# A change to a kernel

A Trainium2 kernel in Tile for eight cores. Each change is traced through the code before it is run; then its result is given, and at the end why.

## The inputs

From the reference program:

~~~python
D_MODEL = 1024
BATCH = 1
SEQ = 2048
DEPTH = 1
CHUNK = 64
N_META = 16
META_PAD = CHUNK - N_META
MIX_WIDTH = D_MODEL
SWA_WIDTH = MIX_WIDTH // 2
GLA_WIDTH = MIX_WIDTH - SWA_WIDTH
SWA_HEAD_DIM = 64
SWA_Q_HEADS = SWA_WIDTH // SWA_HEAD_DIM
SWA_KV_HEADS = 2
SWA_GROUP = SWA_Q_HEADS // SWA_KV_HEADS
WINDOW = 128
WINDOW_CHUNKS = WINDOW // CHUNK
GLA_HEADS = 4
GLA_V_DIM = GLA_WIDTH // GLA_HEADS
GLA_K_DIM = GLA_V_DIM // 2
GLA_GATE_RANK = 16
GLA_GATE_NORMALIZER = 16.0
D_FF = -(-8 * D_MODEL // (3 * 256)) * 256
RMS_EPS = 1e-6
NEG_INF = -1e30
IN_SPLITS = (
    SWA_Q_HEADS * SWA_HEAD_DIM,
    SWA_KV_HEADS * SWA_HEAD_DIM,
    SWA_KV_HEADS * SWA_HEAD_DIM,
    GLA_HEADS * GLA_K_DIM,
    GLA_HEADS * GLA_K_DIM,
    GLA_HEADS * GLA_V_DIM,
    GLA_WIDTH,
    GLA_GATE_RANK,
)
IN_WIDTH = sum(IN_SPLITS)
kernel_name = "hymba_gla_swa_sink_hybrid"
_drawn_inputs = setup_float32
def setup_float32(seed: int = 0) -> dict:
    key = jax.random.key(0)
    ks = jax.random.split(key, 16)
    f32 = jnp.float32
    nrm = lambda k, shape, s: jax.random.normal(k, shape, f32) * s
    return {
        "x": nrm(ks[0], (BATCH, SEQ, D_MODEL), 1.0),
        "meta_tokens": nrm(ks[1], (N_META, D_MODEL), 1.0),
        "norm1_w": 1.0 + nrm(ks[2], (DEPTH, D_MODEL), 0.01),
        "w_in": nrm(ks[3], (DEPTH, D_MODEL, IN_WIDTH), D_MODEL ** -0.5),
        "gla_gate_w2": nrm(ks[4], (DEPTH, GLA_GATE_RANK, GLA_HEADS * GLA_K_DIM), GLA_GATE_RANK ** -0.5),
        "gla_gate_b": nrm(ks[5], (DEPTH, GLA_HEADS * GLA_K_DIM), 0.1),
        "gla_norm_w": 1.0 + nrm(ks[6], (DEPTH, GLA_V_DIM), 0.01),
        "swa_sinks": nrm(ks[7], (DEPTH, SWA_Q_HEADS), 0.5),
        "w_out": nrm(ks[8], (DEPTH, MIX_WIDTH, D_MODEL), MIX_WIDTH ** -0.5),
        "norm2_w": 1.0 + nrm(ks[9], (DEPTH, D_MODEL), 0.01),
        "w_gate": nrm(ks[10], (DEPTH, D_MODEL, D_FF), D_MODEL ** -0.5),
        "w_up": nrm(ks[11], (DEPTH, D_MODEL, D_FF), D_MODEL ** -0.5),
        "w_down": nrm(ks[12], (DEPTH, D_FF, D_MODEL), D_FF ** -0.5),
        "final_norm_w": 1.0 + nrm(ks[13], (D_MODEL,), 0.01),
    }
def setup_float32(seed=0):
    import zlib
    import numpy as np
    out = dict(_drawn_inputs(seed))
    spreads = {}
    factors = {'norm1_w': 6.058,
     'gla_gate_b': 2.77,
     'gla_norm_w': 8.0,
     'swa_sinks': 8.0,
     'norm2_w': 8.0,
     'final_norm_w': 5.49}
    for name, (base, spread) in spreads.items():
        noise = np.random.default_rng([zlib.crc32(name.encode()), seed]).standard_normal(out[name].shape)
        drawn = base * np.exp(spread * noise) if base else spread * noise
        out[name] = __import__('jax').numpy.asarray(drawn.astype(out[name].dtype))
    for name, factor in factors.items():
        out[name] = (out[name] * factor).astype(out[name].dtype)
    return out
def setup_inputs():
    return {k: jnp.asarray(v).astype(jnp.bfloat16) for k, v in setup_float32(0).items()}
~~~

## The kernel

This version passes the check below. Lines that stand in the diff are not repeated here, as marked.

~~~python
import numpy as np
import ml_dtypes
import concourse.bass as bass
import concourse.tile as tile
from concourse import mybir
from concourse.libnrt import (
    PhysicalAddress,
    get_dma_mask_from_physical,
    logical_to_physical_core_id,
)
BF = mybir.dt.bfloat16
F32 = mybir.dt.float32
ACT = mybir.ActivationFunctionType
ALU = mybir.AluOpType
AX = mybir.AxisListType
ENG = mybir.EngineType
GROUPS = [list(range(8))]
EPS = 1e-6
NEG = -1e30
DFF = 2816
NFF = DFF // 128
NKV = 336
def input_shard_spec():
    return {}
def _tables():
    core = np.zeros((8, 80), np.float32)
    for r in range(8):
        core[r, 0] = NEG if r == 0 else 0.0
        core[r, 1] = 1.0 if r == 0 else 0.0
        for j in range(8):
            core[r, 8 + j] = 1.0 if j < r else 0.0
            for i in range(8):
                core[r, 16 + 8 * j + i] = 1.0 if j < i < r else 0.0
# ... lines 34 to 46 stand in the diff
    out = outs[0]
    x = ins["x"]
    w_in = ins["w_in"]
    core_np, const_np = _tables()
    core_d = nc.inline_tensor(core_np, name="core_tab")
    const_d = nc.inline_tensor(const_np, name="const_tab")
    from contextlib import ExitStack
    es = ExitStack()
    with es:
        cp = es.enter_context(tc.tile_pool(name="cp", bufs=1))
        wp = es.enter_context(tc.tile_pool(name="wp", bufs=1))
        wr = es.enter_context(tc.tile_pool(name="wr", bufs=6))
        sp = es.enter_context(tc.tile_pool(name="sp", bufs=2))
        pm = es.enter_context(tc.tile_pool(name="pm", bufs=5, space=bass.MemoryType.PSUM))
        pt = es.enter_context(tc.tile_pool(name="pt", bufs=3, space=bass.MemoryType.PSUM))
        p1 = tc.tile_pool(name="p1", bufs=1)
        ph1 = p1.__enter__()
        def mm_bank(shape, dt=F32):
            return pm.tile(shape, dt, name="mmb", tag="mmb")
        pid = nc.sync.partition_id()
        x0 = cp.tile([128, 2, 1024], BF, name="x0")
# ... lines 68 to 82 stand in the diff
        wC = wp.tile([128, 8, 1024], BF, name="wC", offset=20736)
# ... lines 84 to 107 stand in the diff
            nc.sync.dma_start(
                out=wo[:, 4 * i : 4 * i + 4, :], in_=wov[512 * i : 512 * i + 512, :].rearrange("(i p) c -> p i c", p=128)
            )
        GB = 2
        NB = NFF // GB
        wg_t, wu_t, wd_t = [], [], []
        gv_ = ins["w_gate"][0].rearrange("(k p) c -> p k c", p=128)
        uv_ = ins["w_up"][0].rearrange("(k p) c -> p k c", p=128)
        for b in range(NB):
            for nm, lst, src in (("wg", wg_t, gv_), ("wu", wu_t, uv_)):
                t = wr.tile([128, 8, GB * 128], BF, name=f"{nm}{b}", tag=nm)
                nc.sync.dma_start(out=t[:], in_=src[:, :, b * GB * 128 : (b + 1) * GB * 128])
                lst.append(t)
        dv_ = ins["w_down"][0].rearrange("(k p) c -> p k c", p=128)
        for b in range(NB):
            t = wp.tile([128, GB, 1024], BF, name=f"wd{b}", offset=4096 * b)
            nc.sync.dma_start(out=t[:], in_=dv_[:, b * GB : (b + 1) * GB, :])
            wd_t.append(t)
        ident = const[:, 0:128]
        mstr = const[:, 128:256]
        ones = const[:, 256:384]
        epst = cp.tile([128, 1], F32, name="epst")
# ... lines 130 to 189 stand in the diff
        nc.vector.tensor_copy(glrT[0:16, :], gp[0:16, 0:NKV])
        la = ph1.tile([128, 3, 256], BF, name="la")
        zb = mm_bank([128, 2, 256])
        zm = mm_bank([128, 2, 256])
        for tt in range(2):
            nc.tensor.matmul(zb[:, tt, :], glrT[:, 80 + 128 * tt : 208 + 128 * tt], w2a[:], start=True, stop=True)
        nc.tensor.matmul(zm[0:16, 0, :], glrT[:, 0:16], w2a[:], start=True, stop=True)
        def logsig(dst, z, np_, w):
            a = ph1.tile([128, 512], F32, name="lsa", tag="lsa")
# ... lines 199 to 207 stand in the diff
        sfm = mm_bank([128, 512])
        esx = ph1.tile([128, 3, 256], F32, name="esx")
        for tt in range(2):
            nc.tensor.matmul(sfx[:, tt, :], mstr, la[:, tt, :], start=True, stop=True)
        nc.tensor.matmul(sfm[0:16, 0:256], mstr[0:16, 0:16], la[0:16, 2, :], start=True, stop=True)
        for pr in range(2):
            for tt in range(2):
                nc.tensor.matmul(
                    sfm[:, 256 + 8 * pr : 264 + 8 * pr],
                    la[:, tt, 128 * pr : 128 * pr + 128],
                    const[:, 384 + 8 * tt : 392 + 8 * tt],
                    start=tt == 0,
                    stop=tt == 1,
                )
        nc.scalar.activation(esx[:, 0:2, :], sfx[:], ACT.Exp)
        nc.scalar.activation(esx[0:16, 2, :], sfm[0:16, 0:256], ACT.Exp)
        lg = ph1.tile([128, 2, 8], F32, name="lg")
        nc.vector.tensor_copy(lg[:], sfm[:, 256:272].rearrange("p (a b) -> p a b", a=2))
        dec = ph1.tile([128, 2, 8], F32, name="dec")
        nc.scalar.activation(dec[:], lg[:], ACT.Exp)
        gv = ph1.tile([128, 3, 512], BF, name="gv")
        for t in (2, 0, 1):
            np_ = 16 if t == 2 else 128
            c0 = 0 if t == 2 else 80 + 128 * t
            kp = mm_bank([128, 512])
            vp = mm_bank([128, 512])
            for k in range(8):
                nc.tensor.matmul(kp[:np_, 0:256], hnT[:, k, c0 : c0 + np_], wA[:, k, 0:256], start=k == 0, stop=k == 7)
                nc.tensor.matmul(vp[:np_, :], hnT[:, k, c0 : c0 + np_], wA[:, k, 256:768], start=k == 0, stop=k == 7)
            nc.scalar.copy(gv[:np_, t, :], vp[:np_, :])
            kv = kp[:, 0:256].rearrange("p (r h d) -> p r h d", r=2, h=2)
            ev = esx[:, t, :].rearrange("p (r h d) -> p r h d", r=2, h=2)
            for h in range(2):
                if t == 2:
                    nc.vector.tensor_tensor(kzm[:, h, :, 64 * h : 64 * h + 64], kv[0:16, :, h, :], ev[0:16, :, h, :], ALU.mult)
                else:
                    for par in range(2):
                        ps_ = slice(64 * par, 64 * par + 64)
                        nc.vector.tensor_tensor(
                            kz[t][ps_, par, h, :, 64 * h : 64 * h + 64], kv[ps_, :, h, :], ev[ps_, :, h, :], ALU.mult
                        )
        um = mm_bank([128, 2, 256])
        for pr in range(2):
            for h in range(2):
                nc.tensor.matmul(
                    um[:, pr, 0:128], kzm[:, h, pr, :], gv[0:16, 2, 256 * pr + 128 * h : 256 * pr + 128 * h + 128],
                    start=h == 0, stop=h == 1,
                )
        sloc = ph1.tile([128, 5, 2, 128], F32, name="sloc")
        nc.vector.tensor_scalar(sloc[:, 0, :, :], um[:, :, 0:128], core[:, 1:2], None, ALU.mult)
        for n in range(4):
            tt, par = n // 2, n % 2
            u = mm_bank([128, 2, 256])
            for pr in range(2):
                for h in range(2):
                    nc.tensor.matmul(
                        u[:, pr, 0:128], kz[tt][:, par, h, pr, :], gv[:, tt, 256 * pr + 128 * h : 256 * pr + 128 * h + 128],
                        start=h == 0, stop=h == 1,
                    )
            for pr in range(2):
                nc.vector.scalar_tensor_tensor(
                    sloc[:, n + 1, pr, :], sloc[:, n, pr, :], dec[:, pr, n : n + 1], u[:, pr, 0:128], ALU.mult, ALU.add
                )
        snd = ph1.tile([128, 260], BF, name="snd")
        nc.vector.tensor_copy(snd[:, 0:256], sloc[:, 4, :, :].rearrange("p a b -> p (a b)"))
        nc.vector.tensor_copy(snd[:, 256:258], lg[:, :, 7])
        nc.vector.tensor_tensor(snd[:, 258:260], lg[:, :, 7], snd[:, 256:258], ALU.subtract)
        rcv = ph1.tile([128, 8, 260], BF, name="rcv")
        with tc.collective(replica_groups=GROUPS, shared_outs=[rcv[:]], sems=1, stream="st") as cc:
# ... lines 277 to 297 stand in the diff
                nc.tensor.matmul(b[:, 0:256], wC[:, k, 128 * i : 128 * i + 128], hnT[:, k, 80:336], start=k == 0, stop=k == 7)
            nc.scalar.mul(qT[:, :, i, :], b[:, 0:256].rearrange("p (n q) -> p n q", n=4), 0.125)
        for n in range(5):
            c0, np_ = (16 + 64 * n, 128) if n < 4 else (0, 16)
# ... lines 302 to 311 stand in the diff
                nc.tensor.matmul(
                    b[:, 0:256], wC[:, k, 768 + 128 * pr : 896 + 128 * pr], hnT[:, k, 80:336], start=k == 0, stop=k == 7
                )
# ... lines 315 to 355 stand in the diff
        wt = ph1.tile([128, 2, 8, 8], F32, name="wt")
        for pr in range(2):
            nc.vector.tensor_tensor(
                wt[:, pr],
                rT[:, pr, :].unsqueeze(1).to_broadcast([128, 8, 8]),
                core[:, 16:80].rearrange("p (j i) -> p j i", j=8),
                ALU.mult,
            )
        wj = ph1.tile([128, 2, 8], F32, name="wj")
        nc.vector.tensor_reduce(wj[:], wt[:], AX.X, ALU.add)
        nc.scalar.activation(wj[:], wj[:], ACT.Exp)
        nc.vector.tensor_tensor(wj[:], wj[:], core[:, 8:16].unsqueeze(1).to_broadcast([128, 2, 8]), ALU.mult)
        sin = ph1.tile([128, 2, 128], F32, name="sin")
        for pr in range(2):
            for j in range(7):
                uj = rcv[:, j, 128 * pr : 128 * pr + 128]
                if j == 0:
                    nc.vector.tensor_scalar(sin[:, pr, :], uj, wj[:, pr, 0:1], None, ALU.mult)
                else:
                    nc.vector.scalar_tensor_tensor(sin[:, pr, :], uj, wj[:, pr, j : j + 1], sin[:, pr, :], ALU.mult, ALU.add)
        sbf = ph1.tile([128, 4, 2, 128], BF, name="sbf")
        for n in range(4):
            for pr in range(2):
# ... lines 379 to 389 stand in the diff
            for n in range(4):
                nc.tensor.matmul(
                    ob[:, :, 64 * n : 64 * n + 64], sbf[:, n, pr, :], gqz[:, pr, :, 64 * n : 64 * n + 64], start=True, stop=True
                )
            osq = ph1.tile([128, 2, 256], BF, name="osq", tag="osq", bufs=2)
            nc.scalar.activation(osq[:], ob[:], ACT.Square)
            sb = mm_bank([128, 2, 256])
            nc.tensor.matmul(sb[:], ones, osq[:], start=True, stop=True)
# ... lines 398 to 409 stand in the diff
                for kt in range(8):
                    src = mixS if kt < 4 else mixG
                    nc.tensor.matmul(
                        b[:], src[:, kt % 4, 128 * tt : 128 * tt + 128], wo[:, kt, 512 * dh : 512 * dh + 512],
                        start=kt == 0, stop=kt == 7,
# ... lines 415 to 475 stand in the diff
~~~

## The check

Each version is built for the chip and then run in the instruction-level simulator with its race detector on. The run must end, and the outputs must be finite and agree with the reference within bounds. A version can fail by a data race, a semaphore race, a deadlock, NaN or inf, wrong values, a read of memory that it has not written, or a refusal by the build. The simulator fills memory that was never written with NaN and refuses most reads of bytes that still belong to an earlier tile. Tile gives a tile its slot at its first write; tiles of one tag take their slots in the order in which the code first writes them, while other ready work may be reordered; a deadlock over slots is found when the kernel is built.

## Change 1, to the kernel above

~~~diff
--- before.py
+++ after.py
@@ -34,13 +34,13 @@
     c = np.zeros((128, 400), np.float32)
     c[:, 0:128] = np.eye(128)
     a = np.arange(128)
-    c[:, 128:256] = (a[:, None] > a[None, :]) & (a[:, None] // 64 == a[None, :] // 64)
+    c[:, 128:256] = ((a[:, None] > a[None, :]) & (a[:, None] // 64 == a[None, :] // 64)) / 16.0
     c[:, 256:384] = 1.0
     for tt in range(2):
         for n in range(4):
             ch = 2 * tt + a // 64
-            c[:, 384 + 8 * tt + n] = ch == n
-            c[:, 384 + 8 * tt + 4 + n] = ch <= n
+            c[:, 384 + 8 * tt + n] = (ch == n) / 16.0
+            c[:, 384 + 8 * tt + 4 + n] = (ch <= n) / 16.0
     return core, c.astype(ml_dtypes.bfloat16)
 def kernel(tc, ins, outs):
     nc = tc.nc
@@ -68,15 +68,16 @@
         x2 = ph1.tile([80, 1024], BF, name="x2")
         const = cp.tile([128, 400], BF, name="const")
         core = cp.tile([128, 80], F32, name="core")
-        nc.scalar.dma_start(out=const[:], in_=const_d[:, :])
+        wrow = ph1.tile([17, 128], BF, name="wrow")
+        nf = cp.tile([128, 1024], BF, name="nf")
         for tt in range(2):
             nc.sync.dma_start(out=x0[:, tt, :], in_=x[0, bass.ds(pid * 256 + tt * 128, 128), :])
+        nc.sync.dma_start(out=x2[16:80, :], in_=x[0, bass.ds((pid * 256 + 1984) % 2048, 64), :])
+        nc.scalar.dma_start(out=const[:], in_=const_d[:, :])
+        nc.scalar.dma_start(out=wrow[0:8, :], in_=ins["norm1_w"][0, :].rearrange("(k p) -> k p", p=128))
+        nc.scalar.dma_start(out=wrow[8:16, :], in_=ins["norm2_w"][0, :].rearrange("(k p) -> k p", p=128))
+        nc.scalar.dma_start(out=wrow[16:17, :], in_=ins["gla_norm_w"][:, :])
         nc.scalar.dma_start(out=x2[0:16, :], in_=ins["meta_tokens"][:, :])
-        nc.sync.dma_start(out=x2[16:80, :], in_=x[0, bass.ds((pid * 256 + 1984) % 2048, 64), :])
-        n1 = ph1.tile([128, 1024], BF, name="n1")
-        n2 = cp.tile([128, 1024], BF, name="n2")
-        nf = cp.tile([128, 1024], BF, name="nf")
-        nc.scalar.dma_start(out=n1[:], in_=ins["norm1_w"][0, :].partition_broadcast(128))
         wi = w_in[0].rearrange("(k p) c -> p k c", p=128)
         wB = wp.tile([128, 8, 528], BF, name="wB", offset=12288)
         wA = wp.tile([128, 8, 768], BF, name="wA", offset=0)
@@ -84,24 +85,21 @@
         for k0 in range(0, 8, 4):
             nc.sync.dma_start(out=wB[:, k0 : k0 + 4, :], in_=wi[:, k0 : k0 + 4, 1792:2320])
         w2a = ph1.tile([17, 256], BF, name="w2a")
-        nc.scalar.dma_start(out=w2a[0:16, :], in_=ins["gla_gate_w2"][0])
-        nc.scalar.dma_start(out=w2a[16:17, :], in_=ins["gla_gate_b"][:, :])
-        nc.scalar.dma_start(out=core[:], in_=core_d[bass.ds(nc.scalar.partition_id(), 1), :].to_broadcast([128, 80]))
-        for k0 in range(0, 8, 4):
-            nc.sync.dma_start(out=wA[:, k0 : k0 + 4, :], in_=wi[:, k0 : k0 + 4, 1024:1792])
-        for k0 in range(0, 8, 4):
-            nc.sync.dma_start(out=wC[:, k0 : k0 + 4, :], in_=wi[:, k0 : k0 + 4, 0:1024])
-        gnw = ph1.tile([128, 1], BF, name="gnw")
-        nc.scalar.dma_start(out=gnw[:], in_=ins["gla_norm_w"][0, :].unsqueeze(1))
+        nc.gpsimd.dma_start(out=w2a[0:16, :], in_=ins["gla_gate_w2"][0])
+        nc.gpsimd.dma_start(out=w2a[16:17, :], in_=ins["gla_gate_b"][:, :])
         sk_bf = ph1.tile([128, 4], BF, name="sk_bf")
         sview = ins["swa_sinks"].rearrange("o (g r h) -> r o g h", g=2, r=2)
         for r_ in range(2):
-            nc.scalar.dma_start(
+            nc.gpsimd.dma_start(
                 out=sk_bf[64 * r_ : 64 * r_ + 64, :].rearrange("p (g h) -> p g h", g=2),
                 in_=sview[r_].to_broadcast([64, 2, 2]),
             )
-        nc.scalar.dma_start(out=n2[:], in_=ins["norm2_w"][0, :].partition_broadcast(128))
-        nc.scalar.dma_start(out=nf[:], in_=ins["final_norm_w"][:].partition_broadcast(128))
+        for k0 in range(0, 8, 4):
+            nc.sync.dma_start(out=wA[:, k0 : k0 + 4, :], in_=wi[:, k0 : k0 + 4, 1024:1792])
+        nc.sync.dma_start(out=core[:], in_=core_d[bass.ds(pid, 1), :].to_broadcast([128, 80]))
+        for k0 in range(0, 8, 4):
+            nc.sync.dma_start(out=wC[:, k0 : k0 + 4, :], in_=wi[:, k0 : k0 + 4, 0:1024])
+        nc.sync.dma_start(out=nf[:], in_=ins["final_norm_w"][:].partition_broadcast(128))
         wo = wp.tile([128, 8, 1024], BF, name="wo", offset=45056)
         wov = ins["w_out"][0]
         for i in range(2):
@@ -130,60 +128,77 @@
         nc.vector.memset(epst[:], EPS)
         mhalf = cp.tile([128, 1], F32, name="mhalf")
         nc.vector.memset(mhalf[:], -0.5)
-        skf = ph1.tile([128, 4], F32, name="skf")
-        nc.vector.tensor_copy(skf[:], sk_bf[:])
-        gnf = ph1.tile([128, 1], F32, name="gnf")
-        nc.vector.tensor_copy(gnf[:], gnw[:])
-        pbuf = []
-        for i in range(4):
-            t = ph1.tile([128, 2, 256], BF, name=f"pbuf{i}")
-            nc.gpsimd.memset(t[:], 0.0)
-            pbuf.append(t)
+        glrT = ph1.tile([17, NKV], BF, name="glrT")
+        nc.gpsimd.memset(glrT[:], 1.0)
+        kz = []
+        for tt in range(2):
+            t = ph1.tile([128, 2, 2, 2, 128], BF, name=f"kz{tt}")
+            nc.vector.memset(t[:], 0.0)
+            kz.append(t)
+        kzm = ph1.tile([16, 2, 2, 128], BF, name="kzm")
+        nc.vector.memset(kzm[:], 0.0)
         kT = ph1.tile([128, 2, 2, NKV], BF, name="kT")
-        nc.gpsimd.memset(kT[:], 0.0)
+        nc.vector.memset(kT[:], 0.0)
         vwin = ph1.tile([128, 4, 2, 2, 128], BF, name="vwin")
         nc.gpsimd.memset(vwin[:], 0.0)
-        vmeta = ph1.tile([128, 2, 2, 128], BF, name="vmeta")
+        vmeta = ph1.tile([128, 2, 128], BF, name="vmeta")
         nc.gpsimd.memset(vmeta[:], 0.0)
         gqz = ph1.tile([128, 2, 2, 256], BF, name="gqz")
         nc.gpsimd.memset(gqz[:], 0.0)
-        kz = []
-        for tt in range(2):
-            t = ph1.tile([128, 2, 2, 2, 128], BF, name=f"kz{tt}")
-            nc.gpsimd.memset(t[:], 0.0)
-            kz.append(t)
-        kzm = ph1.tile([16, 2, 2, 128], BF, name="kzm")
-        nc.gpsimd.memset(kzm[:], 0.0)
-        glrT = ph1.tile([17, NKV], BF, name="glrT")
-        nc.gpsimd.memset(glrT[:], 1.0)
+        pbuf = []
+        for i in range(4):
+            t = ph1.tile([128, 320], BF, name=f"pbuf{i}")
+            nc.gpsimd.memset(t[:, 145:160], 0.0)
+            pbuf.append(t)
+        skf = ph1.tile([128, 4], F32, name="skf")
+        nc.gpsimd.tensor_copy(skf[:], sk_bf[:])
+        wcol = cp.tile([128, 17], F32, name="wcol")
+        wps = pt.tile([128, 8, 128], BF, name="trp", tag="trp")
+        nc.tensor.transpose(wps[:, 0, 0:17], wrow[:], ident[0:17, 0:17])
+        nc.vector.tensor_copy(wcol[:], wps[:, 0, 0:17])
+        gnf = wcol[:, 16:17]
         hnT = ph1.tile([128, 8, NKV], BF, name="hnT")
-        def rstd_of(ss, np_, tag):
-            ln = sp.tile([128, 1], F32, name="ln" + tag, tag="ln")
-            r = sp.tile([128, 1], F32, name="rstd" + tag, tag="rstd", bufs=4)
-            nc.scalar.activation(ln[:np_], ss[:np_], ACT.Ln, bias=epst[:np_], scale=1.0 / 1024)
-            nc.scalar.activation(r[:np_], ln[:np_], ACT.Exp, scale=-0.5)
+        def rstd_of(ss, np_):
+            r = sp.tile([128, 1], F32, name="rstd", tag="rstd", bufs=4)
+            nc.gpsimd.scalar_tensor_tensor(r[:np_], ss[:np_], EPS, mhalf[:np_], ALU.add, ALU.pow)
             return r
-        def sumsq(src, np_, eng):
+        def meansq(src, np_, eng):
             ss = sp.tile([128, 1], F32, name="ss", tag="ss", bufs=4)
             junk = sp.tile([128, 1024], BF, name="junk", tag="junk")
             if eng == "act":
-                nc.scalar.activation(junk[:np_], src, ACT.Square, accum_out=ss[:np_])
+                nc.scalar.activation(junk[:np_], src, ACT.Square, scale=1.0 / 32, accum_out=ss[:np_])
             else:
-                nc.vector.scalar_tensor_tensor(junk[:np_], src, 1.0, src, ALU.mult, ALU.mult, accum_out=ss[:np_])
+                nc.vector.scalar_tensor_tensor(
+                    junk[:np_], src, 1.0 / 1024, src, ALU.mult, ALU.mult, accum_out=ss[:np_]
+                )
             return ss
-        def transpose_to(dst, src, np_):
+        def transpose_to(dst, src, np_, w0):
             ps = pt.tile([128, 8, 128], BF, name="trp", tag="trp")
             for k in range(8):
                 nc.tensor.transpose(ps[:, k, :np_], src[:, 128 * k : 128 * k + 128], ident[:np_, :np_])
-            nc.scalar.copy(dst[:, 0:4, :], ps[:, 0:4, :np_])
-            nc.vector.tensor_copy(dst[:, 4:8, :], ps[:, 4:8, :np_])
+            for h in range(2):
+                ks = slice(4 * h, 4 * h + 4)
+                nc.vector.tensor_tensor(
+                    dst[:, ks, :], ps[:, ks, :np_],
+                    wcol[:, w0 + 4 * h : w0 + 4 * h + 4].unsqueeze(2).to_broadcast([128, 4, np_]), ALU.mult,
+                )
         for t in range(3):
             src, np_, c0 = (x0[:, t, :], 128, 80 + 128 * t) if t < 2 else (x2[:], 80, 0)
-            ss = sumsq(src, np_, "dve" if t == 1 else "act")
-            r = rstd_of(ss, np_, str(t))
+            ss = meansq(src, np_, "dve" if t == 1 else "act")
+            r = rstd_of(ss, np_)
             xn = sp.tile([128, 1024], BF, name="xn", tag="xn")
-            nc.vector.scalar_tensor_tensor(xn[:np_], src, r[:np_], n1[:np_], ALU.mult, ALU.mult)
-            transpose_to(hnT[:, :, c0 : c0 + np_], xn[:np_], np_)
+            nc.vector.tensor_scalar(xn[:np_], src, r[:np_], None, ALU.mult)
+            transpose_to(hnT[:, :, c0 : c0 + np_], xn[:np_], np_, 0)
+        sg = ph1.tile([128, 4, 256], F32, name="sg")
+        for hh in range(2):
+            b = mm_bank([128, 2, 256])
+            for j in range(2):
+                h = 2 * hh + j
+                for k in range(8):
+                    nc.tensor.matmul(
+                        b[:, j, :], wB[:, k, 128 * h : 128 * h + 128], hnT[:, k, 80:336], start=k == 0, stop=k == 7
+                    )
+            nc.scalar.activation(sg[:, 2 * hh : 2 * hh + 2, :], b[:], ACT.Silu)
         gp = mm_bank([128, 512])
         for k in range(8):
             nc.tensor.matmul(gp[0:16, 0:NKV], wB[:, k, 512:528], hnT[:, k, :], start=k == 0, stop=k == 7)
@@ -199,9 +214,7 @@
             nc.scalar.activation(a[:np_, :w], z, ACT.Abs)
             nc.scalar.activation(a[:np_, :w], a[:np_, :w], ACT.Exp, scale=-1.0)
             nc.scalar.activation(a[:np_, :w], a[:np_, :w], ACT.Ln, bias=1.0)
-            b = ph1.tile([128, 512], F32, name="lsb", tag="lsb")
-            nc.vector.tensor_scalar(b[:np_, :w], z, 0.0, 1.0 / 16, ALU.min, ALU.mult)
-            nc.vector.scalar_tensor_tensor(dst, a[:np_, :w], -1.0 / 16, b[:np_, :w], ALU.mult, ALU.add)
+            nc.vector.scalar_tensor_tensor(dst, z, 0.0, a[:np_, :w], ALU.min, ALU.subtract)
         logsig(la[:, 0:2, :].rearrange("p a b -> p (a b)"), zb[:].rearrange("p a b -> p (a b)"), 128, 512)
         logsig(la[0:16, 2, :], zm[0:16, 0, :], 16, 256)
         sfx = mm_bank([128, 2, 256])
@@ -277,21 +290,14 @@
             (rs,) = cc.sems
             inc = cc.remote_dma_broadcast_einops(rcv[:], snd[:], remote_sem=rs, repeat="R p f -> S p R f")
             cc.wait_inc(rs, inc, acquire=[rcv[:]])
-        ggT = ph1.tile([128, 4, 256], BF, name="ggT")
-        for h in range(4):
-            b = mm_bank([128, 512])
-            for k in range(8):
-                nc.tensor.matmul(b[:, 0:256], wB[:, k, 128 * h : 128 * h + 128], hnT[:, k, 80:336], start=k == 0, stop=k == 7)
-            nc.scalar.copy(ggT[:, h, :], b[:, 0:256])
         qT = ph1.tile([128, 4, 4, 64], BF, name="qT")
         b = mm_bank([128, 512])
         for k in range(8):
             nc.tensor.matmul(b[:, 0:NKV], wC[:, k, 512:640], hnT[:, k, :], start=k == 0, stop=k == 7)
         for g in range(2):
+            o = 1 - g
             nc.vector.tensor_copy(kT[64 * g : 64 * g + 64, g, g, :], b[64 * g : 64 * g + 64, 0:NKV])
-        for g in range(2):
-            o = 1 - g
-            nc.gpsimd.dma_start(out=kT[64 * o : 64 * o + 64, g, o, :], in_=kT[64 * g : 64 * g + 64, g, g, :])
+            nc.scalar.copy(kT[64 * o : 64 * o + 64, g, o, :], b[64 * g : 64 * g + 64, 0:NKV])
         for i in range(4):
             b = mm_bank([128, 512])
             for k in range(8):
@@ -302,10 +308,13 @@
             b = mm_bank([128, 512])
             for k in range(8):
                 nc.tensor.matmul(b[:np_, 0:128], hnT[:, k, c0 : c0 + np_], wC[:, k, 640:768], start=k == 0, stop=k == 7)
-            dstv = vwin[:, n] if n < 4 else vmeta
-            for g in range(2):
-                for h in range(2):
-                    nc.vector.tensor_copy(dstv[:np_, g, h, 64 * h : 64 * h + 64], b[:np_, 64 * g : 64 * g + 64])
+            for h in range(2):
+                src = b[:np_, 0:128].rearrange("p (g d) -> p g d", g=2)
+                dst = vwin[:, n, :, h, 64 * h : 64 * h + 64] if n < 4 else vmeta[32 * h : 32 * h + 16, :, 64 * h : 64 * h + 64]
+                if h == 0:
+                    nc.scalar.copy(dst, src)
+                else:
+                    nc.vector.tensor_copy(dst, src)
         for pr in range(2):
             b = mm_bank([128, 512])
             for k in range(8):
@@ -315,41 +324,48 @@
             for h in range(2):
                 nc.scalar.mul(gqz[64 * h : 64 * h + 64, pr, h, :], b[64 * h : 64 * h + 64, 0:256], 0.125)
         mixS = cp.tile([128, 4, 256], BF, name="mixS")
-        for n in range(4):
+        def attend(n):
             ov = mm_bank([128, 512])
             for g in range(2):
-                s = mm_bank([128, 2, 256])
-                for hf in range(2):
-                    lq = qT[:, n, 2 * g : 2 * g + 2, :].rearrange("p i q -> p (i q)")
-                    nc.tensor.matmul(s[:, hf, 0:128], lq, kT[:, g, hf, 16 + 64 * n : 144 + 64 * n], start=True, stop=True)
-                    nc.tensor.matmul(s[:, hf, 128:144], lq, kT[:, g, hf, 0:16], start=True, stop=True)
-                nc.vector.tensor_copy(s[:, :, 144], skf[:, 2 * g : 2 * g + 2])
+                s = mm_bank([128, 512])
+                lq = qT[:, n, 2 * g : 2 * g + 2, :].rearrange("p i q -> p (i q)")
+                win = slice(16 + 64 * n, 144 + 64 * n)
+                nc.tensor.matmul(s[:, 0:128], lq, kT[:, g, 0, win], start=True, stop=True)
+                nc.tensor.matmul(s[:, 128:144], lq, kT[:, g, 0, 0:16], start=True, stop=True)
+                nc.tensor.matmul(s[:, 160:176], lq, kT[:, g, 1, 0:16], start=True, stop=True)
+                nc.tensor.matmul(s[:, 176:304], lq, kT[:, g, 1, win], start=True, stop=True)
+                sv_ = s[:, 0:320].rearrange("p (h c) -> p h c", h=2)
+                nc.vector.tensor_copy(sv_[:, :, 144], skf[:, 2 * g : 2 * g + 2])
                 if n == 0:
-                    nc.vector.tensor_scalar(s[:, :, 0:64], s[:, :, 0:64], core[:, 0:1], None, ALU.add)
+                    nc.vector.tensor_scalar(s[:, 0:64], s[:, 0:64], core[:, 0:1], None, ALU.add)
+                    nc.vector.tensor_scalar(s[:, 176:240], s[:, 176:240], core[:, 0:1], None, ALU.add)
                 nm = sp.tile([128, 2], F32, name="nm", tag="nm", bufs=3)
-                nc.vector.tensor_reduce(nm[:], s[:, :, 0:145], AX.X, ALU.max, negate=True)
+                nc.vector.tensor_reduce(nm[:], sv_[:, :, 0:145], AX.X, ALU.max, negate=True)
                 p = pbuf[(2 * n + g) % 4]
                 den = sp.tile([128, 2], F32, name="den", tag="den", bufs=3)
                 for hf in range(2):
-                    nc.scalar.activation(
-                        p[:, hf, 0:145], s[:, hf, 0:145], ACT.Exp, bias=nm[:, hf : hf + 1], accum_out=den[:, hf : hf + 1]
-                    )
+                    cs = slice(160 * hf, 160 * hf + 145)
+                    nc.scalar.activation(p[:, cs], s[:, cs], ACT.Exp, bias=nm[:, hf : hf + 1], accum_out=den[:, hf : hf + 1])
                 rd = sp.tile([128, 2], F32, name="rd", tag="rd", bufs=3)
                 nc.vector.reciprocal(rd[:], den[:])
                 for hf in range(2):
-                    nc.vector.tensor_scalar(p[:, hf, 0:145], p[:, hf, 0:145], rd[:, hf : hf + 1], None, ALU.mult)
+                    cs = slice(160 * hf, 160 * hf + 145)
+                    nc.vector.tensor_scalar(p[:, cs], p[:, cs], rd[:, hf : hf + 1], None, ALU.mult)
                 pp = pt.tile([128, 8, 128], BF, name="trp", tag="trp")
-                for hf in range(2):
-                    for m in range(2):
-                        nc.tensor.transpose(pp[:, 2 * hf + m, :], p[:, hf, 128 * m : 128 * m + 128], ident)
-                pT = ph1.tile([128, 4, 128], BF, name="pT", tag="pT", bufs=2)
-                nc.vector.tensor_copy(pT[:], pp[:, 0:4, :])
-                pv = pT[:].rearrange("p (h m) r -> p h m r", m=2)
-                for hf in range(2):
-                    og = ov[:, 128 * g : 128 * g + 128]
-                    nc.tensor.matmul(og, vwin[:, n, g, hf, :], pv[:, hf, 0, :], start=hf == 0, stop=False)
-                    nc.tensor.matmul(og, vmeta[:, g, hf, :], pv[:, hf, 1, :], start=False, stop=hf == 1)
+                for m, c0 in enumerate((0, 176, 128)):
+                    nc.tensor.transpose(pp[:, m, :], p[:, c0 : c0 + 128], ident)
+                pT = ph1.tile([128, 3, 128], BF, name="pT", tag="pT", bufs=3)
+                if g == 0:
+                    nc.vector.tensor_copy(pT[:], pp[:, 0:3, :])
+                else:
+                    nc.scalar.copy(pT[:], pp[:, 0:3, :])
+                og = ov[:, 128 * g : 128 * g + 128]
+                nc.tensor.matmul(og, vwin[:, n, g, 0, :], pT[:, 0, :], start=True, stop=False)
+                nc.tensor.matmul(og, vwin[:, n, g, 1, :], pT[:, 1, :], start=False, stop=False)
+                nc.tensor.matmul(og, vmeta[:, g, :], pT[:, 2, :], start=False, stop=True)
             nc.scalar.copy(mixS[:, :, 64 * n : 64 * n + 64], ov[:, 0:256].rearrange("p (i q) -> p i q", i=4))
+        for n in range(3):
+            attend(n)
         rT = ph1.tile([128, 2, 8], F32, name="rT")
         rTv = rcv[:, :, 256:260].rearrange("p r a -> p a r")
         nc.vector.tensor_tensor(rT[:], rTv[:, 0:2, :], rTv[:, 2:4, :], ALU.add)
@@ -379,11 +395,6 @@
                 nc.vector.scalar_tensor_tensor(
                     sbf[:, n, pr, :], sin[:, pr, :], dec[:, pr, 4 + n : 5 + n], sloc[:, n + 1, pr, :], ALU.mult, ALU.add
                 )
-        sg = ph1.tile([128, 4, 256], F32, name="sg")
-        nc.scalar.activation(sg[:], ggT[:], ACT.Exp, scale=-1.0)
-        nc.vector.tensor_scalar(sg[:], sg[:], 1e38, 1.0, ALU.min, ALU.add)
-        nc.vector.reciprocal(sg[:], sg[:])
-        nc.vector.scalar_tensor_tensor(sg[:], sg[:], gnf[:], ggT[:], ALU.mult, ALU.mult)
         mixG = cp.tile([128, 4, 256], BF, name="mixG")
         for pr in range(2):
             ob = mm_bank([128, 2, 256])
@@ -398,12 +409,21 @@
             rr = ph1.tile([128, 2, 256], F32, name="rr", tag="rr", bufs=2)
             nc.scalar.activation(rr[:], sb[:], ACT.Ln, bias=epst[:], scale=1.0 / 128)
             nc.scalar.activation(rr[:], rr[:], ACT.Exp, scale=-0.5)
-            nc.vector.tensor_tensor(rr[:], rr[:], sg[:, 2 * pr : 2 * pr + 2, :], ALU.mult)
+            nc.vector.scalar_tensor_tensor(rr[:], rr[:], gnf, sg[:, 2 * pr : 2 * pr + 2, :], ALU.mult, ALU.mult)
             nc.vector.tensor_tensor(mixG[:, 2 * pr : 2 * pr + 2, :], rr[:], ob[:], ALU.mult)
+        attend(3)
         p1.__exit__(None, None, None)
         ph2 = es.enter_context(tc.tile_pool(name="p2", bufs=1, reuse_waits="tile"))
         h1 = ph2.tile([128, 2, 1024], F32, name="h1")
         h2T = ph2.tile([128, 8, 256], BF, name="h2T")
+        ssq = ph2.tile([128, 2, 4], F32, name="ssq")
+        def square_sum(src, col, w):
+            junk = sp.tile([128, 1024], BF, name="junk", tag="junk")
+            nc.scalar.activation(junk[:, :w], src, ACT.Square, scale=1.0 / 32, accum_out=col)
+        def rstd_sum(cols):
+            v = sp.tile([128, 1], F32, name="fv", tag="fv")
+            nc.vector.tensor_reduce(v[:], cols, AX.X, ALU.add)
+            return rstd_of(v, 128)
         for tt in range(2):
             for dh in range(2):
                 b = mm_bank([128, 512])
@@ -415,61 +435,78 @@
                     )
                 sl = slice(512 * dh, 512 * dh + 512)
                 nc.vector.tensor_tensor(h1[:, tt, sl], b[:], x0[:, tt, sl], ALU.add)
-            ss = sumsq(h1[:, tt, :], 128, "act")
-            r = rstd_of(ss, 128, f"h{tt}")
+                square_sum(h1[:, tt, sl], ssq[:, tt, dh : dh + 1], 512)
+            r = rstd_sum(ssq[:, tt, 0:2])
             xn = sp.tile([128, 1024], BF, name="xn", tag="xn")
-            nc.vector.scalar_tensor_tensor(xn[:], h1[:, tt, :], r[:], n2[:], ALU.mult, ALU.mult)
-            transpose_to(h2T[:, :, 128 * tt : 128 * tt + 128], xn[:], 128)
+            nc.vector.tensor_scalar(xn[:], h1[:, tt, :], r[:], None, ALU.mult)
+            transpose_to(h2T[:, :, 128 * tt : 128 * tt + 128], xn[:], 128, 8)
         act = ph2.tile([128, NFF, 256], BF, name="act")
-        for f in range(NFF):
+        def ffn_up(f, c0, w_):
             b = mm_bank([128, 2, 256])
             bi, bo = f // GB, (f % GB) * 128
             for w, lst in ((0, wg_t), (1, wu_t)):
                 for k in range(8):
-                    nc.tensor.matmul(b[:, w, :], lst[bi][:, k, bo : bo + 128], h2T[:, k, :], start=k == 0, stop=k == 7)
+                    nc.tensor.matmul(
+                        b[:, w, 0:w_], lst[bi][:, k, bo : bo + 128], h2T[:, k, c0 : c0 + w_], start=k == 0, stop=k == 7
+                    )
             sl_ = ph2.tile([128, 256], F32, name="sil", tag="sil", bufs=2)
-            nc.scalar.activation(sl_[:], b[:, 0, :], ACT.Silu)
-            nc.vector.tensor_tensor(act[:, f, :], sl_[:], b[:, 1, :], ALU.mult)
+            nc.scalar.activation(sl_[:, 0:w_], b[:, 0, 0:w_], ACT.Silu)
+            nc.vector.tensor_tensor(act[:, f, c0 : c0 + w_], sl_[:, 0:w_], b[:, 1, 0:w_], ALU.mult)
+        NSPLIT = 4
+        for f in range(NSPLIT):
+            ffn_up(f, 0, 128)
+        for f in range(NSPLIT):
+            ffn_up(f, 128, 128)
+        for f in range(NSPLIT, NFF):
+            ffn_up(f, 0, 256)
         fin = ph2.tile([128, 2, 1024], BF, name="fin")
         recv = [
             wp.tile([128, 8, 1024], BF, name="recv0", offset=45056),
             ph2.tile([128, 8, 1024], BF, name="recv1"),
         ]
+        ov = out[0].rearrange("(r t p) d -> t p r d", r=8, t=2)
         for tt in range(2):
-            for dh in range(2):
+            fs = ph2.tile([128, 4], F32, name=f"fs{tt}")
+            hn = h1[:, tt, :]
+            parts = ((0, 512), (512, 512)) if tt == 0 else ((0, 512), (512, 384), (896, 128))
+            for i, (d0, w) in enumerate(parts):
                 b = mm_bank([128, 512])
                 for f in range(NFF):
                     nc.tensor.matmul(
-                        b[:], act[:, f, 128 * tt : 128 * tt + 128], wd_t[f // GB][:, f % GB, 512 * dh : 512 * dh + 512],
+                        b[:, 0:w], act[:, f, 128 * tt : 128 * tt + 128], wd_t[f // GB][:, f % GB, d0 : d0 + w],
                         start=f == 0, stop=f == NFF - 1,
                     )
-                sl = slice(512 * dh, 512 * dh + 512)
-                nc.vector.tensor_tensor(h1[:, tt, sl], b[:], h1[:, tt, sl], ALU.add)
-            ss = sumsq(h1[:, tt, :], 128, "act")
-            v = sp.tile([128, 1], F32, name="fv", tag="fv")
-            nc.vector.tensor_scalar(v[:], ss[:], 1.0 / 1024, EPS, ALU.mult, ALU.add)
-            r = sp.tile([128, 1], F32, name="fr", tag="fr")
-            nc.gpsimd.tensor_tensor(r[:], v[:], mhalf[:], ALU.pow)
-            nc.vector.scalar_tensor_tensor(fin[:, tt, :], h1[:, tt, :], r[:], nf[:], ALU.mult, ALU.mult)
-            ov = out[0].rearrange("(r t p) d -> t p r d", r=8, t=2)
-            with tc.collective(replica_groups=GROUPS, shared_outs=[recv[tt][:]], sems=1, stream=f"g{tt}") as cc:
-                (gs,) = cc.sems
+                sl = slice(d0, d0 + w)
+                nc.vector.tensor_tensor(hn[:, sl], b[:, 0:w], hn[:, sl], ALU.add)
+                square_sum(hn[:, sl], fs[:, i : i + 1], w)
+                nc.vector.tensor_tensor(hn[:, sl], hn[:, sl], nf[:, sl], ALU.mult)
+            r = rstd_sum(fs[:, 0 : len(parts)])
+            nc.vector.tensor_scalar(fin[:, tt, 0:640], hn[:, 0:640], r[:], None, ALU.mult)
+            nc.scalar.mul(fin[:, tt, 640:1024], hn[:, 640:1024], r[:])
+            PIECES = 1 if tt == 0 else 4
+            rows = 128 // PIECES
+            with tc.collective(replica_groups=GROUPS, shared_outs=[recv[tt][:]], sems=PIECES, stream=f"g{tt}") as cc:
                 for arm in tc.SwitchCoreId([ENG.Pool, ENG.SP], n=128):
                     rank = arm.logical % 8
                     base = arm.logical - rank
                     root = logical_to_physical_core_id(base, arm.node_id_4)
                     pa = PhysicalAddress.from_phys(root, node_id=arm.node_id_4)
                     if rank:
-                        cc.remote_dma(
-                            recv[tt][:, rank, :], fin[:, tt, :], remote_sem=gs, pid=pa.pnc, routing_id=pa.rid,
-                            dma_engine_mask=get_dma_mask_from_physical(int(arm) % 128, root),
-                        )
+                        for i in range(PIECES):
+                            ps_ = slice(rows * i, rows * i + rows)
+                            cc.remote_dma(
+                                recv[tt][ps_, rank, :], fin[ps_, tt, :], remote_sem=cc.sems[i], pid=pa.pnc,
+                                routing_id=pa.rid,
+                                dma_engine_mask=get_dma_mask_from_physical(int(arm) % 128, root),
+                            )
                     else:
                         cc.wait_entry_barrier(synchronizes=[])
                         tot = 0
                         for r_ in range(1, 8):
                             ph = logical_to_physical_core_id(base + r_, arm.node_id_4)
                             tot += bin(get_dma_mask_from_physical(ph, root)).count("1")
-                        cc.wait_inc(gs, tot, acquire=[recv[tt][:]])
-                        nc.sync.dma_start(out=ov[tt, :, 1:8, :], in_=recv[tt][:, 1:8, :])
                         nc.sync.dma_start(out=ov[tt, :, 0, :], in_=fin[:, tt, :])
+                        for i in range(PIECES):
+                            ps_ = slice(rows * i, rows * i + rows)
+                            cc.wait_inc(cc.sems[i], tot, acquire=[recv[tt][ps_]])
+                            nc.sync.dma_start(out=ov[tt, ps_, 1:8, :], in_=recv[tt][ps_, 1:8, :])
~~~

### Trace

1. The hunks, in order.
 - Tables: `mstr` and the decay columns at 384 are divided by 16.
 - Loads: `wrow` [17,128] replaces `n1`, `n2` and `gnw`. Small loads move to other queues, and `core` loads on sync with `pid`.
 - Setup: memsets change engine, `pbuf` becomes [128,320], `vmeta` becomes [128,2,128], and `wcol` is new.
 - Norms: `rstd_of` goes to Pool, `meansq` is prescaled, and `transpose_to` multiplies by `wcol`. `sg` moves up and uses Silu.
 - `logsig` loses its `/16`.
 - The `kT` cross copies go from DMA to ScalarE. The V copies and `attend` are rebuilt, and attend(3) is moved later.
 - Phase 2: partial square sums, a split FFN, unequal down-projection parts, and four remote pieces for tt=1.

2. Does the 1/16 still occur exactly once? `dst` is now `min(z,0) - a`, where a is ln(1+exp(-|z|)). `la` reaches `sfx` and `sfm` only through `mstr`, `mstr[0:16, 0:16]` and `const[:, 384 + 8 * tt ...]`. All three carry 1/16, which is exact in bf16. The operands are one PSUM tensor and one SBUF tensor, within the limit of one PSUM input. The factor is neither lost nor doubled.

3. The weights. Rows 0..7 of `wrow` are norm1, rows 8..15 norm2 and row 16 the GLA norm, so all 17 rows are written before `nc.tensor.transpose(wps[:, 0, 0:17], wrow[:], ident[0:17, 0:17])`. The result is column k = `norm1_w[128k+p]`. An odd count of 2-byte elements is suspicious here: the Trainium skill's PSUM page says the last one is paired with zero, which clears the half-word at column 17. Only 0:17 is read, so `wcol` holds right values.
 `transpose_to` with w0=0 uses columns 0..3 and 4..7; with w0=8 it uses 8..11 and 12..15. This matches `dst[:, ks, :]`, whose k indexes 128-feature blocks. `gnf` is column 16, fp32, and has the shape [128,1] that the pointer scalar needs.

4. The statistics. ScalarE squares x/32, so the sum is the sum of squares divided by 1024. VectorE uses x/1024 times x, the same quantity. Pool then forms (ss + EPS)^-0.5 with `mhalf` as the second tensor; every operand is in SBUF, and the earlier code already ran `ALU.pow` on Pool. Whether the builder takes this combined form on Pool is not shown by the printed lines, and the Trainium skill does not say. No printed line contradicts it.

5. `sg`. For hh=0, j=0 finishes k=0..7 in columns 0..255 before j=1 starts in 256..511. The second start clears bits, not data, and the first group has ended, so both halves are right. Silu of the gate replaces the gate times its sigmoid; `gnf` is applied once later, in the `rr` multiply.

6. Cross-partition copies. For g=0, `kT[64:128, 0, 1, :]` takes `b[0:64, 0:336]`; for g=1, `kT[0:64, 1, 0, :]` takes `b[64:128]`. Contents equal those of the DMA that was removed. Its completion wait disappears with it, and Tile tracks the new ScalarE write as the producer for the score matmuls. VectorE and ScalarE both read bank b, and the same-bank tracking serializes them. For n=4, h=1 the source is partitions 0..15 and the destination `vmeta[32:48, :, 64:128]`, starting on a quadrant boundary with both shapes [16,2,64].

7. `attend`, n=0, g=0. Matmuls write s columns 0:128, 128:144, 160:176 and 176:304. `sv_[:, :, 144]` writes 144 and 304. The reduce reads 0:145 and 160:305, all written. Each matmul is a one-instruction group, so the repeated starts harm nothing. The rank-0 mask covers 0:64 and 176:240, the first 64 window keys of each head.
 The exponentials fill p 0:145 and 160:305. Are unwritten bytes transposed? The starts 0, 176 and 128 read 0:128, 176:304 and 128:256. The gap 145:160 is closed by `nc.gpsimd.memset(t[:, 145:160], 0.0)`, and nothing later overwrites it; 305:320 is never read.

8. The third transpose yields rows 0..15 meta for head 0, row 16 its sink, 17..31 zeros, 32..47 meta for head 1, and 48..127 a part of head 1's window. `vmeta` is nonzero only in rows 0..15 (columns 0:64) and 32..47 (columns 64:128), so the extra rows multiply zeros and are finite. Column 304, the second sink, is counted in `den` but not transposed, as it should be. In `ov`, g=0 completes with stop before g=1 starts in columns 128:256.

9. Reuse. Buffer indices run 0,1 / 2,3 / 0,1 and, for attend(3), 2,3. `mmb` has 5 slots; within attend the first writes go s, ov, s, and each s frees after its two exponentials, so no ring of waits forms. `trp` has 3 one-bank slots, making 8 banks in all. attend(3) writes `mixS` columns 192:256 before `p1.__exit__` and before the output projection. SBUF shrinks: `n1`, `n2`, `lsb` and `ggT` go and the additions are small.

10. FFN. Trips f=0..3 at c0=0 read only `h2T` columns 0:128; the same f at c0=128 follows, then f=4..21 at full width. Every `act` column is written once. Weight slot 0 frees after f=1 of the second pass; the load of block 6 waits for that, yet no instruction of the first eight trips needs block 6. The wait is satisfiable. `ssq` columns 0 and 1 are both written before the reduce of 0:2.

11. Down projection. For tt=1 the parts are 0:512, 512:896 and 896:1024, covering 1024. The square reads `hn` before the in-place multiply by `nf`, and the tracked write-after-read keeps that order. `fs` columns 0..2 are read and all written; the inner `i` loop rebinds `i` only after its use. `fin` splits at 640 between VectorE and ScalarE with r as a per-partition scale, which ScalarE supports.

12. Collective. For tt=1, piece i covers rows 32i..32i+31 and has its own `cc.sems[i]`. Could another piece's completions fill a wait? Each semaphore receives exactly one transfer from each of seven senders, and `tot` sums the popcounts of those senders' masks, so no. `recv` slots 1..7 of each row piece are read only after that piece's own wait, with `acquire=[recv[tt][ps_]]`. The root's own `fin` store needs no remote data.
 The receiver's unwritten slot 0 is not read. How the builder counts a 32-row transfer per mask bit is not printed; the same mask and popcount formula are on both sides.

13. Weighing: the riskiest new access is the packed probability transpose, closed by the memset of 145:160 and the zero rows of `vmeta`. Remaining doubt lies with builder acceptance of the Pool power form and the piecewise remote transfers. No fault was traced; the forecast is that the check is met.

Verdict before the run: it passes the check (chance of passing: 80 in 100).

### Result

The version was refused by the build.

~~~text
ValueError: I-256: Engine Pool is invalid for TensorScalarPtr instruction. Must be DVE. A scalar_tensor_tensor runs only on the Vector engine (DVE), and the compiler refuses the program. Use nc.vector.scalar_tensor_tensor
~~~

## Trying a fix

The message says that Pool is an invalid engine for the TensorScalarPtr instruction, and that a `scalar_tensor_tensor` runs only on the Vector engine (DVE). Change 1 set this off in `rstd_of`, which now calls `nc.gpsimd.scalar_tensor_tensor` to form (ss + EPS)^-0.5 in one instruction. Step 4 left this very form open; the earlier code ran only the power on Pool, as `nc.gpsimd.tensor_tensor` with `mhalf`. The other printed `scalar_tensor_tensor` calls are all on `nc.vector`. A repair has to add EPS and raise to -0.5 without that instruction. Moving the combined form to VectorE would need a power that no printed line runs there. Two Pool `tensor_tensor` instructions, with `epst` and then `mhalf`, keep the statistic on Pool and serve every caller.

~~~diff
--- before.py
+++ after.py
@@ -161,5 +161,6 @@
         def rstd_of(ss, np_):
             r = sp.tile([128, 1], F32, name="rstd", tag="rstd", bufs=4)
-            nc.gpsimd.scalar_tensor_tensor(r[:np_], ss[:np_], EPS, mhalf[:np_], ALU.add, ALU.pow)
+            nc.gpsimd.tensor_tensor(r[:np_], ss[:np_], epst[:np_], ALU.add)
+            nc.gpsimd.tensor_tensor(r[:np_], r[:np_], mhalf[:np_], ALU.pow)
             return r
         def meansq(src, np_, eng):
~~~

Both instructions are `tensor_tensor` on Pool, the form that the version before the change already used for `ALU.pow`. `epst` and `mhalf` are fp32 [128,1] tiles in `cp`, set before the first norm. The power reads exactly the elements of `r` that the add wrote, on the same partitions, and no tile is added. The main risk is a second fault hidden by the early refusal, most likely in the four remote pieces or the transpose of 17 columns. Chance of passing: 77 in 100.

The patched version passed the check.

The run confirms that the check accepts two Pool `tensor_tensor` instructions in `rstd_of`, and that the rest of change 1, the remote pieces and the 17-column transpose included, meets it once this form is gone. The patched version was not run on a chip. The patch cures the fault and gives up only the fusion of add and power into one instruction. No other printed line puts `scalar_tensor_tensor` on Pool.

## Why change 1 failed

The deciding rule comes from the build's message: a `scalar_tensor_tensor` is legal on the Vector engine only, whatever its ALU operations, shapes or schedule. Before the change `rstd_of` used two ScalarE activations, and the final norm formed its mean square plus EPS with `nc.vector.tensor_scalar` and gave Pool only the power, as a `tensor_tensor`. No printed Pool line used the refused form.

On a chip. The build refuses this version, so no program exists and nothing reaches a chip.

The trace in hindsight. Step 4 reached the line and let it go. It wrote that "the earlier code already ran `ALU.pow` on Pool", but that code was `nc.gpsimd.tensor_tensor(r[:], v[:], mhalf[:], ALU.pow)`, another instruction. Legality of the ALU operation was carried over to a different instruction form. "No printed line contradicts it" then closed the step on an absence.

The printed code gave a warning: every printed `scalar_tensor_tensor` of the passing kernel is on `nc.vector`, and its final norm did the multiply and add on VectorE before handing only the power to Pool. That pattern raises the suspicion without proving the rule.

Step 13 named "the Pool power form" as remaining doubt, yet ranked the probability transpose as the riskiest access. The patched version leaves that transpose and the piecewise transfers as they were, and it passes.

To carry over. When a change moves or fuses an operation onto Pool, check the exact instruction form against that engine, not just the ALU operation: a Pool `tensor_tensor` with `ALU.pow` does not show that a Pool `scalar_tensor_tensor` is accepted, and the build refuses the latter.
